# A change to a kernel

A Trainium2 kernel in Tile. Each change is traced through the code before it is run; then its result is given, and at the end why.

## The inputs

From the reference program:

~~~python
D_MODEL = 1024
BATCH = 1
SEQ = 512
DEPTH = 1
GRID_W = 64
CTX_LEN = 256
EPS = 1e-6
N_MOD = 6
SSD_EXPAND = 2
D_SSD = SSD_EXPAND * D_MODEL
SSD_HEADDIM = 64
SSD_HEADS = D_SSD // SSD_HEADDIM
SSD_GROUPS = 4
SSD_HPG = SSD_HEADS // SSD_GROUPS
SSD_STATE = 128
SSD_CONV = 3
SSD_CHUNK = 128
D_BC = SSD_GROUPS * SSD_STATE
D_XBC = D_SSD + 2 * D_BC
DT_MIN = 1e-3
DT_MAX = 1e-1
ATT_HEADS = 16
ATT_KV_HEADS = 4
ATT_GROUP = ATT_HEADS // ATT_KV_HEADS
ATT_HEADDIM = 64
WINDOW = 128
ATT_BLOCK = 128
D_Q = ATT_HEADS * ATT_HEADDIM
D_KV = ATT_KV_HEADS * ATT_HEADDIM
ROPE_BASE = 10000.0
D_FF = 2816
FFN_CONV = 3
N_BRANCH = 2
Z0 = 0
XBC0 = Z0 + D_SSD
DT0 = XBC0 + D_XBC
Q0 = DT0 + 2 * SSD_HEADS
K0 = Q0 + D_Q
V0 = K0 + D_KV
G0 = V0 + D_KV
D_IN = G0 + N_BRANCH * D_MODEL
kernel_name = 'hybrid_ssd_swa_convffn_dit_block'
_drawn_inputs = setup_inputs
def setup_inputs(seed: int = 0) -> dict:
    key = jax.random.key(seed)
    ks = jax.random.split(key, 24)
    f32 = jnp.float32
    def nrm(k, shape, scale):
        return jax.random.normal(k, shape, f32) * scale
    dt0 = jnp.exp(jax.random.uniform(ks[10], (DEPTH, 2, SSD_HEADS), f32,
                                     math.log(DT_MIN), math.log(DT_MAX)))
    return {
        'x': nrm(ks[0], (BATCH, SEQ, D_MODEL), 1.0),
        'c': nrm(ks[1], (BATCH, D_MODEL), 1.0),
        'ctx': nrm(ks[2], (BATCH, CTX_LEN, D_MODEL), 1.0),
        'c_ctx': nrm(ks[3], (D_MODEL,), 1.0),
        'w_mod': nrm(ks[4], (DEPTH, D_MODEL, N_MOD * D_MODEL), 0.5 * D_MODEL ** -0.5),
        'b_mod': nrm(ks[5], (DEPTH, N_MOD * D_MODEL), 0.01),
        'norm1_g': 1.0 + nrm(ks[6], (DEPTH, D_MODEL), 0.05),
        'norm2_g': 1.0 + nrm(ks[7], (DEPTH, D_MODEL), 0.05),
        'w_in': nrm(ks[8], (DEPTH, D_MODEL, D_IN), D_MODEL ** -0.5),
        'ssd_conv_w': nrm(ks[9], (DEPTH, SSD_CONV, D_XBC), SSD_CONV ** -0.5),
        'ssd_conv_b': nrm(ks[11], (DEPTH, D_XBC), 0.01),
        'ssd_dt_bias': dt0 + jnp.log(-jnp.expm1(-dt0)),
        'ssd_a_log': jnp.log(jax.random.uniform(ks[12], (DEPTH, 2, SSD_HEADS), f32, 1.0, 16.0)),
        'ssd_d': 1.0 + nrm(ks[13], (DEPTH, SSD_HEADS), 0.1),
        'ssd_norm_g': 1.0 + nrm(ks[14], (DEPTH, D_SSD), 0.05),
        'w_o_ssd': nrm(ks[15], (DEPTH, D_SSD, D_MODEL), D_SSD ** -0.5),
        'w_o_att': nrm(ks[16], (DEPTH, D_Q, D_MODEL), D_Q ** -0.5),
        'att_sink': nrm(ks[17], (DEPTH, ATT_HEADS), 0.5),
        'w_out': nrm(ks[18], (DEPTH, D_MODEL, D_MODEL), D_MODEL ** -0.5),
        'w_up': nrm(ks[19], (DEPTH, D_MODEL, 2 * D_FF), D_MODEL ** -0.5),
        'ffn_conv_w': nrm(ks[20], (DEPTH, FFN_CONV, 2 * D_FF), FFN_CONV ** -0.5),
        'ffn_conv_b': nrm(ks[21], (DEPTH, 2 * D_FF), 0.01),
        'w_down': nrm(ks[22], (DEPTH, D_FF, D_MODEL), D_FF ** -0.5),
        'final_g': 1.0 + nrm(ks[23], (D_MODEL,), 0.05),
    }
def setup_inputs(seed=0):
    import zlib
    import numpy as np
    out = dict(_drawn_inputs(seed))
    spreads = {}
    factors = {'ctx': 3.87,
     'b_mod': 5.243,
     'norm1_g': 4.355,
     'norm2_g': 3.575,
     'ssd_conv_b': 23.441,
     'ssd_d': 55.552,
     'ssd_norm_g': 6.632,
     'att_sink': 8.0,
     'ffn_conv_b': 8.0}
    for name, (base, spread) in spreads.items():
        noise = np.random.default_rng([zlib.crc32(name.encode()), seed]).standard_normal(out[name].shape)
        drawn = base * np.exp(spread * noise) if base else spread * noise
        out[name] = __import__('jax').numpy.asarray(drawn.astype(out[name].dtype))
    for name, factor in factors.items():
        out[name] = (out[name] * factor).astype(out[name].dtype)
    return out
~~~

## The kernel

This version passes the check below. Parts that the changes do not touch are left out, as marked.

~~~python
from contextlib import ExitStack
import numpy as np
import concourse.bass as bass
import concourse.tile as tile
from concourse import bacc, bass_utils, mybir
from concourse._compat import with_exitstack
F32 = mybir.dt.float32
F32R = mybir.dt.float32r
U8 = mybir.dt.uint8
AF = mybir.ActivationFunctionType
ALU = mybir.AluOpType
AX = mybir.AxisListType
PSUM = bass.MemoryType.PSUM
DRAM = bass.MemoryType.DRAM
P = 128
D = 1024
L = 512
LC = 256
KT = D // P
EPS = 1e-6
NFF = 22
NEG = -1e30
V_BMOD = 0
V_N1 = 48
V_N2 = 56
V_FG = 64
V_SG = 72
V_CW = 88
V_CB = 160
V_FW = 184
V_FB = 316
NV = 360
def raw(ap):
    return ap.bitcast(F32)
# ... lines 35 to 64 left out
):
    nc = tc.nc
    V, S, G, T = nc.vector, nc.scalar, nc.gpsimd, nc.tensor
    cpool = ctx.enter_context(tc.tile_pool(name="cpool", bufs=1))
    wpool = ctx.enter_context(tc.tile_pool(name="wpool", bufs=2))
    hpool = ctx.enter_context(tc.tile_pool(name="hpool", bufs=1))
    tpool = ctx.enter_context(tc.tile_pool(name="tpool", bufs=2))
    dpool = ctx.enter_context(tc.tile_pool(name="dpool", bufs=1, space=DRAM))
    banks_ = {}
    def psum_pools(**sizes):
        if banks_:
            banks_["s"].close()
        s = banks_["s"] = ExitStack()
        for name, (n, w) in sizes.items():
            pool = s.enter_context(tc.tile_pool(name="p" + name, bufs=n, space=PSUM, reuse_waits="tile"))
            banks_[name] = pool, w
    def bank(name):
        pool, w = banks_[name]
        return pool.tile([P, 512 * w], F32, tag=name, name=name)
    psum_pools(acc=(3, 1), mis=(5, 1))
    ctx.callback(lambda: banks_["s"].close())
    def dump(name, ap):
        if dbg is not None and name in dbg:
            nc.sync.dma_start(dbg[name], ap)
    def accb():
        return bank("acc")
    def misb():
        return bank("mis")
    TMP = {"ta": 3, "tb": 2, "tc": 2, "te": 2, "tm": 1}
    def tmp(tag):
        return tpool.tile([P, 512], F32, tag=tag, name=tag, bufs=TMP[tag])
# ... lines 96 to 110 left out
    for i in range(24):
        src["x", i] = wx[i], 1024
    for i in range(2 * NFF):
        src["up", i] = wup[i], 1024
    def load_raw(key):
        a, n = src[key]
        r = wpool.tile([P, 1024], F32, tag="raw", name="wraw", bufs=3)
        nc.sync.dma_start(r[:, :n], a)
        return r, n
    def split(r, n, hi, lo):
        S.copy(hi[:, :n], r[:, :n])
        V.tensor_tensor(lo[:, :n], r[:, :n], raw(hi[:, :n]), ALU.subtract)
    def load(key):
        r, n = load_raw(key)
        if key[0] == "m":
            return r
        hi = wpool.tile([P, 1024], F32R, tag="whi", name="whi", bufs=2)
        lo = wpool.tile([P, 1024], F32R, tag="wlo", name="wlo", bufs=2)
        split(r, n, hi, lo)
        return hi, lo
    def run(prog, ahead=1):
        seq = [k for keys, _ in prog for k in keys]
        have, nload, nuse = {}, 0, 0
        for keys, fn in prog:
            nuse += len(keys)
            while nload < min(nuse + ahead, len(seq)):
                have[seq[nload]] = load(seq[nload])
                nload += 1
            fn(*[have.pop(k) for k in keys])
    def weave(a, b):
        r, n, m = [], len(a), len(b)
        for i in range(n):
            r.append(a[i])
            r += b[i * m // n : (i + 1) * m // n]
        return r
    BETWEEN = []
    def gemm(targets, w, nk=KT, m=P, k0=0, first=True, last=True, ks=None):
        hi, lo = w
        for k in range(nk) if ks is None else ks:
            wh, wl = hi[:, k * m : (k + 1) * m], lo[:, k * m : (k + 1) * m]
            a, b = first and k == 0, last and k == nk - 1
            for ps, xh, xl in targets:
                T.matmul(ps, wh, xh[:, k0 + k, :], start=a, stop=False)
                T.matmul(ps, wh, xl[:, k0 + k, :], start=False, stop=False)
            for ps, xh, xl in targets:
                T.matmul(ps, wl, xh[:, k0 + k, :], start=False, stop=b)
            if BETWEEN and k % 3 == 1:
                BETWEEN.pop(0)()
    ident = cpool.tile([P, P], F32, name="ident")
    vec = cpool.tile([P, NV], F32, name="vec")
    ccs = cpool.tile([P, KT, 2], F32, name="ccs")
    bcs = cpool.tile([P, 48], F32, name="bcs")
    nsink = cpool.tile([P, 16], F32, name="nsink")
    dtv = cpool.tile([64, 2], F32, name="dtv")
    sel = cpool.tile([P, P], U8, name="sel")
    ones = cpool.tile([P, P], F32, name="ones")
    rmsc = cpool.tile([P, 2], F32, name="rmsc")
    phalf = cpool.tile([P, 4], F32, name="phalf")
    csil = cpool.tile([P, KT, 2], F32, name="csil")
    half = cpool.tile([P, NV - V_CW], F32, name="half")
    a1 = cpool.tile([P, KT, 2], F32, name="a1")
    s1 = cpool.tile([P, KT, 2], F32, name="s1")
    bp1 = cpool.tile([P, KT], F32, name="bp1")
    mod2 = cpool.tile([P, 32], F32, name="mod2")
    ta_d = dpool.tile([8, P, L], F32, name="ta_d")
    ts_d = dpool.tile([8, P, L], F32, name="ts_d")
    zs_d = dpool.tile([16, P, L], F32, name="zs_d")
    ao_d = dpool.tile([8, P, L], F32, name="ao_d")
    yz_d = dpool.tile([16, P, L], F32, name="yz_d")
    cs_d = dpool.tile([64, L], F32, name="cs_d")
    tt_d = dpool.tile([64, 4], F32, name="tt_d")
    def col(base, i):
        return vec[:, base + i : base + i + 1]
    def hcol(base, i):
        return half[:, base - V_CW + i : base - V_CW + i + 1]
    def rms_sums(ps, part, nblk, c, first, last):
        for i in range(nblk):
            T.matmul(
                ps[:, i : i + 1], part[:, i * P : (i + 1) * P], rmsc[:, c : c + 1],
                start=first and i == 0, stop=last, skip_group_check=True,
            )
    def rms_root(ps, nblk, eps):
        rs = cpool.tile([P, 4], F32, tag="rs", name="rs", bufs=2)
        ms = cpool.tile([P, 4], F32, tag="ms", name="ms", bufs=2)
        V.tensor_scalar_add(ms[:, :nblk], ps[:, :nblk], eps)
        G.tensor_tensor(rs[:, :nblk], ms[:, :nblk], phalf[:, :nblk], ALU.pow)
        return rs
    def rms_spread(rs, nblk, late=False):
        pb = misb()
        for i in range(nblk):
            m = T.transpose(pb[:, i * P : (i + 1) * P], rs[:, i : i + 1].to_broadcast([P, P]), ident)
            if i == 0 and late:
                tc.keep_in_program_order(m)
        return pb
    def rms_finish(ps, nblk, eps):
        return rms_spread(rms_root(ps, nblk, eps), nblk)
    def rms_sums_of(parts, nblk, c, eps):
        ps = misb()
        for n, part in enumerate(parts):
            rms_sums(ps, part, nblk, c, n == 0, n == len(parts) - 1)
        return rms_root(ps, nblk, eps)
    def rms_scale(parts, nblk, c, eps):
        return rms_spread(rms_sums_of(parts, nblk, c, eps), nblk)
    def in_sbuf(pb, nblk, name):
        full = hpool.tile([P, nblk * P], F32, tag="rbc%d" % nblk, name=name)
        S.copy(full, pb[:, : nblk * P])
        return full
    hlh = hpool.tile([P, KT, L], F32R, tag="hlh", name="hlh")
    hll = hpool.tile([P, KT, L], F32R, tag="hll", name="hll")
    hch = hpool.tile([P, KT, LC], F32R, tag="hch", name="hch")
    hcl = hpool.tile([P, KT, LC], F32R, tag="hcl", name="hcl")
    LAT = lambda ps: (ps[:, :L], hlh, hll)
    CTX = lambda ps: (ps[:, :LC], hch, hcl)
    ssq = hpool.tile([P, L], F32, name="ssq")
    apool = ExitStack()
    ap = apool.enter_context(tc.tile_pool(name="apool", bufs=1))
    cosb = ap.tile([P, L], F32, name="cosb")
    sinb = ap.tile([P, L], F32, name="sinb")
    winm = ap.tile([P, 896], F32, name="winm")
    banks_first = {}
    with tc.tile_pool(name="spool", bufs=1) as sp:
        xs_ = sp.tile([P, KT, L], F32, name="xsb")
        xc_ = sp.tile([P, KT, LC], F32, name="xcb")
        csil32 = sp.tile([P, KT, 32], F32, name="csil32")
        sel2 = sp.tile([P, 2], F32, name="sel2")
        def load_mod(i):
            t = sp.tile([P, 4, 256], F32, tag="wm", name="wm", bufs=5)
            nc.sync.dma_start(t, wm1[i].rearrange("p (k c) -> p k c", k=4))
            return t
        def load_w0(j):
            r = sp.tile([P, 640], F32, tag="w0", name="w0", bufs=3)
            nc.sync.dma_start(r, w0[j])
            return r
# ... lines 244 to 256 left out
        V.memset(ones, 1.0)
        S.activation(csil, ccs, AF.Tanh, scale=0.5)
        V.scalar_tensor_tensor(csil, csil, 1.0, ccs, ALU.add, ALU.mult)
        V.tensor_scalar_mul(csil, csil, 0.5)
# ... lines 261 to 263 left out
        V.tensor_scalar_add(bp1, vec[:, V_BMOD + 8 : V_BMOD + 16], 1.0)
        pmod, pkc, pq0 = accb(), accb(), accb()
        def mod(j):
            for u in range(2):
                i = 2 * j + u
                w = mod_raw.pop(i) if i in mod_raw else load_mod(i)
                for k in range(4):
                    z = slice(32 * k, 32 * k + 32)
                    T.matmul(pmod[z, 0:256], csil32[:, 4 * u + k, :], w[:, k, :], start=u == 0, stop=u == 1)
            row = tmp("tm")[:, :256]
            S.copy(row, pmod[:, 0:256])
            for i in range(2):
                T.matmul(pmod[:, 256 + 2 * i : 258 + 2 * i], row[:, i * P : (i + 1) * P], sel2, start=True, stop=True)
            V.tensor_scalar(s1[:, j, :], pmod[:, 256:258], col(V_BMOD, j), None, ALU.add)
            V.tensor_scalar(a1[:, j, :], pmod[:, 258:260], bp1[:, j : j + 1], col(V_N1, j), ALU.add, ALU.mult)
        def rms_in(x_, q, n, name):
            for k in range(KT):
                if k == 0:
                    S.activation(q, x_[:, k, :], AF.Square)
                else:
                    sq = tmp(("ta", "tb")[k % 2])[:, :n]
                    S.activation(sq, x_[:, k, :], AF.Square)
                    V.tensor_tensor(q, q, sq, ALU.add)
            return in_sbuf(rms_scale([q], n // P, 0, EPS), n // P, name)
        r_l = rms_in(xs_, ssq, L, "r_l")
        mod(0)
        r_c = rms_in(xc_, tmp("te")[:, :LC], LC, "r_c")
        pk = [misb(), misb()]
        pv = [misb(), misb(), misb()]
        W0 = {}
        def norm(j):
            hi = sp.tile([P, 640], F32R, tag="w0h", name="w0h", bufs=2)
            lo = sp.tile([P, 640], F32R, tag="w0l", name="w0l", bufs=2)
            for i, (x_, r_, hh, hl) in enumerate(((xs_, r_l, hlh, hll), (xc_, r_c, hch, hcl))):
                a, s = a1[:, j, i : i + 1], s1[:, j, i : i + 1]
                xr = x_[:, j, :]
                V.scalar_tensor_tensor(xr, xr, a, r_, ALU.mult, ALU.mult)
                S.activation(hh[:, j, :], xr, AF.Identity, bias=s)
                V.scalar_tensor_tensor(hl[:, j, :], xr, s, raw(hh[:, j, :]), ALU.add, ALU.subtract)
                if i == 0:
                    split(w0_raw.pop(j), 640, hi, lo)
            W0[j] = hi, lo
        def products(j):
            hi, lo = W0.pop(j)
            st, en = j == 0, j == KT - 1
            def stat(c, po, hh, hl, st, en, **kw):
                wh, wl = hi[:, c * P : (c + 1) * P], lo[:, c * P : (c + 1) * P]
                T.matmul(po, wh, hh[:, j, :], start=st, stop=False, **kw)
                T.matmul(po, wh, hl[:, j, :], start=False, stop=False, **kw)
                T.matmul(po, wl, hh[:, j, :], start=False, stop=en, **kw)
            def vals(t, hh, hl, c0):
                wh, wl = hi[:, 384:640], lo[:, 384:640]
                a, b = hh[:, j, c0 : c0 + P], hl[:, j, c0 : c0 + P]
                po = pv[t // 2][:, (t % 2) * 256 : (t % 2) * 256 + 256]
                T.matmul(po, a, wh, start=st and t % 2 == 0, stop=False, skip_group_check=True)
                T.matmul(po, a, wl, start=False, stop=False, skip_group_check=True)
                T.matmul(po, b, wh, start=False, stop=en, skip_group_check=True)
# ... lines 321 to 348 left out
    def z_step(i):
        def fn(w):
            ps = accb()
            gemm([LAT(ps)], w)
            t = tmp("tb")
            S.activation(t, ps, AF.Tanh, scale=0.5)
            o = tmp("te")
            V.scalar_tensor_tensor(o, t, 1.0, ps, ALU.add, ALU.mult)
            nc.sync.dma_start(zs_d[i], o)
        return [("z", i)], fn
    def g_step(i):
        def fn(w):
            ps = accb()
            gemm([LAT(ps)], w)
            t = tmp("tb")
            S.activation(t, ps, AF.Tanh, scale=0.5)
            nc.sync.dma_start((ts_d if i < 8 else ta_d)[i % 8], t)
        return [("g", i)], fn
# ... lines 367 to 369 left out
        def fn(r):
            if kk == 0:
                macc[0] = tmp("tm")
            acc = macc[0]
            for u in range(2):
                k = 2 * kk + u
                sc = csil[:, k, 0:1]
                if k == 0:
                    V.tensor_scalar_mul(acc, r[:, 0:512], sc)
                else:
                    V.scalar_tensor_tensor(acc, r[:, u * 512 : u * 512 + 512], sc, acc, ALU.mult, ALU.add)
            if kk == 3:
                ps = misb()
                for c in range(4):
                    T.matmul(ps[:, c : c + 1], acc[:, c * P : (c + 1) * P], ones[:, 0:1], start=True, stop=True)
                z = slice(4 * cg, 4 * cg + 4)
                V.tensor_tensor(mod2[:, z], ps[:, 0:4], vec[:, V_BMOD + 16 + 4 * cg : V_BMOD + 20 + 4 * cg], ALU.add)
        return [("m", i)], fn
    a2pool = ExitStack()
    a2p = a2pool.enter_context(tc.tile_pool(name="a2pool", bufs=1, reuse_waits="tile"))
    att_pool = ExitStack()
    att = att_pool.enter_context(tc.tile_pool(name="attpool", bufs=1, side="right")).tile([P, 8, L], F32, name="att")
    khi = a2p.tile([P, 4, 768], F32R, name="khi")
    klo = a2p.tile([P, 4, 768], F32R, name="klo")
    vst = a2p.tile([P, 6, 4, P], F32R, name="vst")
    def rope(ps, scale):
        sw = tmp("ta")
        for d, s in ((0, 32), (32, 0), (64, 96), (96, 64)):
            S.activation(sw[d : d + 32, :], ps[s : s + 32, :], AF.Copy, scale=scale)
        r = tmp("tb")
        V.scalar_tensor_tensor(r, ps, scale, cosb, ALU.mult, ALU.mult)
        V.tensor_tensor(sw, sw, sinb, ALU.mult)
        V.tensor_tensor(r, r, sw, ALU.add)
        return r
    def split_k(r, t, lo, hi):
        n = hi - lo
        for u in range(2):
            a, j = 64 * u, 2 * t + u
            for b in (0, 64):
                S.copy(khi[b : b + 64, j, lo:hi], r[a : a + 64, :n])
                V.tensor_tensor(klo[b : b + 64, j, lo:hi], r[a : a + 64, :n], raw(khi[b : b + 64, j, lo:hi]), ALU.subtract)
    def keys(t):
        split_k(rope(pk[t], -0.125), t, 0, L)
        rc = tmp("tc")
        S.activation(rc[:, :LC], pkc[:, t * LC : (t + 1) * LC], AF.Copy, scale=-0.125)
        split_k(rc, t, L, 768)
    Q = {}
    def q_split(ps, t):
        r = rope(ps, 1.0)
        for u in range(2):
            a, b = 64 * u, 64 - 64 * u
            q = a2p.tile([P, L], F32R, tag="q", name="q", bufs=7)
            S.copy(q[a : a + 64, :], r[a : a + 64, :])
            V.tensor_tensor(q[b : b + 64, :], r[a : a + 64, :], raw(q[a : a + 64, :]), ALU.subtract)
            Q[2 * t + u] = q
    def values(t):
        pv_ = pv[t // 2][:, (t % 2) * 256 : (t % 2) * 256 + 256].rearrange("p (h d) -> p h d", h=4)
        S.copy(vst[:, t, :, 0:64], pv_)
        V.tensor_tensor(vst[:, t, :, 64:128], pv_, raw(vst[:, t, :, 0:64]), ALU.subtract)
    def q_step(t):
        def fn(w):
            ps = accb()
            gemm([LAT(ps)], w)
            q_split(ps, t)
        return [("q", t)], fn
# ... lines 435 to 443 left out
    def block(j, b):
        k0, k1 = max(b - 1, 0) * P, min(b + 2, 4) * P
# ... lines 446 to 450 left out
        mneg = a2p.tile([P, 4], F32, tag="mneg", name="mneg", bufs=2)
        den = a2p.tile([P, 4], F32, tag="den", name="den", bufs=2)
        pts = []
        for i in range(4):
# ... lines 455 to 465 left out
            p = a2p.tile([P, 640], F32, tag="p", name="p", bufs=7)
# ... lines 467 to 473 left out
        es = a2p.tile([P, 4], F32, tag="es", name="es", bufs=2)
# ... lines 475 to 481 left out
        for c, t in enumerate(order):
# ... lines 483 to 485 left out
            pth = a2p.tile([P, L], F32R, tag="pth", name="pth", bufs=2)
            ptl = a2p.tile([P, L], F32R, tag="ptl", name="ptl", bufs=2)
# ... lines 488 to 499 left out
    F = {}
# ... lines 501 to 513 left out
    tabp = bpool.enter_context(tc.tile_pool(name="tabp", bufs=1, reuse_waits="tile"))
    TA = tabp.tile([P, 4, P], F32, name="TA")
    TB = tabp.tile([P, 4, P], F32, name="TB")
    TC = tabp.tile([P, 4, 64], F32, name="TC")
    eT = tabp.tile([P, 64, 4], F32, name="eT")
    epool = ExitStack()
    ep = epool.enter_context(tc.tile_pool(name="epool", bufs=1, reuse_waits="tile"))
    atth = ep.tile([P, 8, L], F32R, name="atth")
    attl = ep.tile([P, 8, L], F32R, name="attl")
    def dt_tables(w):
# ... lines 524 to 526 left out
        v = ep.tile(shp, F32, tag="d0", name="dv")
        e = ep.tile(shp, F32, tag="d1", name="de")
        u = ep.tile(shp, F32, tag="d2", name="du")
        u2 = ep.tile(shp, F32, tag="d3", name="du2")
        S.activation(v[:, :L], pl[:64, :L], AF.Identity, bias=dtv[:, 0:1])
        S.activation(v[:, L:], pc[:64, :LC], AF.Identity, bias=dtv[:, 0:1])
        nA = cpool.tile([64, 1], F32, name="nA")
# ... lines 534 to 536 left out
        S.activation(e, e, AF.Exp, scale=-1.0)
# ... lines 538 to 548 left out
        ln = ep.tile([64, L], F32, tag="d4", name="dln")
        V.tensor_scalar(ln, dt[:, :L], 2.0 ** -60, None, ALU.max)
        S.activation(ln, ln, AF.Ln)
        deep = ep.tile([64, L], U8, tag="d5", name="ddeep")
        V.tensor_scalar(deep, v[:, :L], -40.0, None, ALU.is_lt)
        V.copy_predicated(ln, deep, v[:, :L])
        la, cs = e, u
# ... lines 556 to 563 left out
        tt = cpool.tile([64, 6], F32, name="tt")
# ... lines 565 to 568 left out
        tb = cpool.tile([P, 256], F32, name="tb")
        nc.sync.dma_start(tb, tt_d.rearrange("a b -> (a b)").partition_broadcast(P))
        S.activation(eT.rearrange("p a b -> p (a b)"), tb, AF.Exp)
        sa = ep.tile([P, 768], F32, tag="d6", name="dsa")
        sb = ep.tile([P, L], F32, tag="d7", name="dsb")
# ... lines 574 to 587 left out
        ps = misb()
# ... lines 589 to 591 left out
        ps = misb()
# ... lines 593 to 595 left out
        ps = misb()
# ... lines 597 to 599 left out
    def att_split():
        for k in range(8):
            S.copy(atth[:, k, :], att[:, k, :])
            V.tensor_tensor(attl[:, k, :], att[:, k, :], raw(atth[:, k, :]), ALU.subtract)
    def oa_step(o):
        def fn(w):
            ps = accb()
            gemm([(ps, atth, attl)], w)
            t = tmp("te")
            S.copy(t, ps)
            nc.sync.dma_start(ao_d[o], t)
        return [("oa", o)], fn
# ... lines 612 to 615 left out
    bp = bpool.enter_context(tc.tile_pool(name="bpool", bufs=1, reuse_waits="tile"))
    def conv_half(ps, n, base_w, base_b, i, stride, o):
        S.activation(o[:, :n], ps[:, :n], AF.Identity, scale=hcol(base_w, stride + i), bias=hcol(base_b, i))
        V.scalar_tensor_tensor(o[:, 1:n], ps[:, 0 : n - 1], hcol(base_w, i), o[:, 1:n], ALU.mult, ALU.add)
        V.scalar_tensor_tensor(o[:, 0 : n - 1], ps[:, 1:n], hcol(base_w, 2 * stride + i), o[:, 0 : n - 1], ALU.mult, ALU.add)
    def conv_silu(ps, n, i, o):
        a = tmp("ta")
        conv_half(ps, n, V_CW, V_CB, i, 24, a)
        t = tmp("tb")
        S.activation(t[:, :n], a[:, :n], AF.Tanh)
        V.scalar_tensor_tensor(o[:, :n], t[:, :n], 1.0, a[:, :n], ALU.add, ALU.mult)
    def flat(a):
        return a.rearrange("p a b -> p (a b)")
    def h8(a):
        return a.rearrange("p (h d) -> p h d", h=8)
    def bc64(a):
        return a.unsqueeze(2).to_broadcast([P, 8, 64])
    GR = [{} for _ in range(4)]
    TURN = []
    def turn():
        for t, n, put in TURN:
            ps = misb()
            for c in range(n):
                T.transpose(ps[:, c * P : (c + 1) * P], t[:, c * P : (c + 1) * P], ident)
            put(ps)
        TURN.clear()
    def proj_steps(g):
        d = GR[g]
        def b_fn(w):
            d["xs"] = bp.tile([P, 4, 512], F32, tag="xs", name="xs", bufs=2)
            d["xsc"] = bp.tile([P, 2, 512], F32, tag="xsc", name="xsc", bufs=1)
            d["Bkc"] = bp.tile([P, 2, P], F32, tag="Bkc", name="Bkc", bufs=2)
            d["Bk"] = bp.tile([P, 4, P], F32, tag="Bk", name="Bk", bufs=2)
            d["BT"] = bp.tile([P, L], F32, tag="BT", name="BT", bufs=2)
# ... lines 650 to 658 left out
        def c_fn(w):
            d["CT"] = bp.tile([P, L], F32, tag="CT", name="CT", bufs=2)
            pl = accb()
            gemm([LAT(pl)], w)
            turn()
            conv_silu(pl, L, 20 + g, d["CT"])
# ... lines 665 to 686 left out
    def ssd_steps(g):
        d = GR[g]
        def weigh(x, c, w):
            xw = bp.tile([P, 512], F32, tag="xw", name="xw", bufs=2)
            V.tensor_tensor(h8(xw), h8(x[:, c, :]), bc64(w), ALU.mult)
            return xw
        def new_state(dr):
            return bp.tile([P, 512], F32, tag="st%d" % dr, name="st", bufs=4 if dr else 2)
        def weigh_in(dr, c):
            z0 = 32 * dr + 8 * g
            return weigh(d["xs"], c, TA[:, c, 64 + z0 : 72 + z0])
        def advance(s, dr, c, xw):
            z0 = 32 * dr + 8 * g
            ps = misb()
            T.matmul(ps, d["Bk"][:, c, :], xw, start=True, stop=True)
            n = new_state(dr)
            G.tensor_tensor(h8(n), h8(s), bc64(eT[:, z0 : z0 + 8, c]), ALU.mult)
            V.tensor_tensor(n, n, ps, ALU.add)
            return n
        def states():
            d["Sb"] = [None] * 4
            def weigh_ctx(dr):
                z = slice(32 * dr + 8 * g, 32 * dr + 8 * g + 8)
                d["xw"] = [weigh(d["xsc"], c, TC[:, c, z]) for c in range(2)]
            def sum_ctx(dr):
                ps = misb()
                for c in range(2):
                    T.matmul(ps, d["Bkc"][:, c, :], d["xw"][c], start=c == 0, stop=c == 1)
                n = new_state(dr)
                S.copy(n, ps)
                if dr:
                    d["Sb"][3] = n
                else:
                    d["Sf"] = n
            def first():
                turn()
                weigh_ctx(1)
            def second():
                sum_ctx(1)
                weigh_ctx(0)
            def third():
                sum_ctx(0)
                d["xw"] = weigh_in(1, 3)
            def back(c):
                d["Sb"][c - 1] = advance(d["Sb"][c], 1, c, d["xw"])
                if c > 1:
                    d["xw"] = weigh_in(1, c - 1)
            BETWEEN.extend([first, second, third] + [lambda c=c: back(c) for c in (3, 2, 1)])
            d["y"] = bp.tile([P, 4, 512], F32, tag="y", name="y", bufs=1)
        def chunk_in(c):
            fb = []
            for dr in range(2):
                f = bp.tile([P, 8, P], F32, tag="fb", name="fb", bufs=4)
# ... lines 740 to 742 left out
                nc.sync.dma_start(f, a)
                fb.append(f)
            cb = misb()
            tok = slice(c * P, (c + 1) * P)
            T.matmul(cb[:, :P], d["BT"][:, tok], d["CT"][:, tok], start=True, stop=True)
            cbd = bp.tile([P, 1], F32, tag="cbd", name="cbd", bufs=2)
            junk = bp.tile([P, P], F32, tag="junk", name="junk", bufs=1)
            V.tensor_tensor_reduce(
                junk, cb[:, :P], ident, op0=ALU.mult, op1=ALU.add, scale=1.0, scalar=0.0, accum_out=cbd
            )
            coef = bp.tile([P, 8], F32, tag="coef", name="coef", bufs=2)
            V.scalar_tensor_tensor(coef, TB[:, c, 96 + 8 * g : 104 + 8 * g], cbd, bcs[:, 8 * g : 8 * g + 8], ALU.mult, ALU.add)
            d["E"], d["coef"] = [], coef
            for q in range(2):
                E = bp.tile([P, 4, P], F32, tag="E", name="E", bufs=3)
                eb = misb()
                F4 = fb[0][:, 4 * q : 4 * q + 4, :]
                for u in range(4):
# ... lines 761 to 767 left out
                V.tensor_tensor(E, E, cb[:, :P].unsqueeze(1).to_broadcast([P, 4, P]), ALU.mult)
                d["E"].append(E)
        def chunk_out(c):
            xs, y, coef = d["xs"], d["y"], d["coef"]
            tok = slice(c * P, (c + 1) * P)
            parts = []
            for dr, s in ((0, d["Sf"]), (1, d["Sb"][c])):
                ps = misb()
                T.matmul(ps, d["CT"][:, tok], s, start=True, stop=True)
                z0 = 32 * dr + 8 * g
                t = tmp("te")
                V.tensor_tensor(h8(t), h8(ps), bc64(TB[:, c, z0 : z0 + 8]), ALU.mult)
                parts.append(t)
            yd = misb()
            for h in range(8):
                T.matmul(
                    yd[:, h * 64 : (h + 1) * 64], d["E"][h // 4][:, h % 4, :], xs[:, c, h * 64 : (h + 1) * 64],
                    start=True, stop=True,
                )
            dx = bp.tile([P, 512], F32, tag="tf", name="dx", bufs=1)
            G.tensor_tensor(h8(dx), h8(xs[:, c, :]), bc64(coef), ALU.mult)
            G.tensor_tensor(dx, dx, parts[1], ALU.add)
            G.tensor_tensor(dx, dx, parts[0], ALU.add)
            V.tensor_tensor(y[:, c, :], yd, dx, ALU.add)
            if c < 3:
                d["Sf"] = advance(d["Sf"], 0, c, weigh_in(0, c))
        def gate():
# ... lines 795 to 797 left out
            for ct in range(4):
                i = 4 * g + ct
                zt = bp.tile([P, L], F32, tag="zs", name="zs", bufs=2)
                nc.sync.dma_start(zt, zs_d[i])
                ps = misb()
                for c in range(4):
                    T.transpose(ps[:, c * P : (c + 1) * P], y[:, c, ct * P : (ct + 1) * P], ident)
                yz = bp.tile([P, 512], F32, tag="tg", name="yz", bufs=2)
                V.tensor_tensor(yz, ps, zt, ALU.mult)
                nc.sync.dma_start(yz_d[i], yz)
                if i == 0:
                    S.activation(ssq, yz, AF.Square)
                else:
                    sq = bp.tile([P, 512], F32, tag="th", name="sq", bufs=1)
                    S.activation(sq, yz, AF.Square)
                    G.tensor_tensor(ssq, ssq, sq, ALU.add)
        r = [([], states)]
        for c in range(4):
# ... lines 816 to 819 left out
    for g in range(4):
        s = ssd_steps(g)
        f = fill[n2 + g : n2 + 1 + g]
        b = proj_steps(g + 1) if g < 3 else fill[n2 + 4 : n3]
        m = msteps[2 * g : 2 * g + 2]
        prog += s[0:1] + f + b[0:1] + s[1:2] + m[0:1] + b[1:2]
        for c in range(4):
            prog += s[2 + 2 * c : 4 + 2 * c] if c < 3 else s[8:9]
            prog += b[2 + c : 3 + c]
            if c == 1:
# ... lines 830 to 834 left out
    cp = c1pool.enter_context(tc.tile_pool(name="c1pool", bufs=1, reuse_waits="tile"))
    ldt = [cp.tile([P, L], F32, name="ld%d" % i) for i in range(3)]
    yh, yl = [None] * 4, [None] * 4
    for i, n in ((0, "h"), (3, "h"), (0, "l"), (1, "h"), (1, "l"), (2, "h"), (2, "l"), (3, "l")):
        (yh if n == "h" else yl)[i] = cp.tile([P, 4, L], F32R, name="y%s%d" % (n, i))
    def y_split():
        for k in range(16):
            t = tmp("ta") if k < 4 else ldt[k % 3] if k % 6 < 3 else cp.tile([P, L], F32, tag="ld", name="ld", bufs=3)
            nc.sync.dma_start(t, yz_d[k])
            h, l = yh[k // 4][:, k % 4, :], yl[k // 4][:, k % 4, :]
            S.activation(h, t, AF.Copy, scale=col(V_SG, k))
            V.scalar_tensor_tensor(l, t, col(V_SG, k), raw(h), ALU.mult, ALU.subtract)
    mh = hpool.tile([P, 8, L], F32R, tag="hlh", name="mh")
    ml = hpool.tile([P, 8, L], F32R, tag="hll", name="ml")
    def os_step(o):
        def fn(w0, w1):
            ld = []
            for i, s in enumerate((ts_d, ta_d, ao_d)):
                t = ldt[i] if o % 2 else cp.tile([P, L], F32, tag="ld", name="ld", bufs=3)
                nc.sync.dma_start(t, s[o])
                ld.append(t)
            ts, ta, ao = ld
            if o > 1:
                gates(ts, ta, ao)
            ps = accb()
            for u in range(4):
                gemm([(ps, yh[u], yl[u])], (w0, w1)[u // 2], k0=-4 * (u % 2), first=u == 0, last=u == 3, ks=range(4 * (u % 2), 4 * (u % 2) + 4))
            if o == 0:
                rs = rms_sums_of([ssq], 4, 1, 4.0 * EPS)
                F["os"] = lambda: merge(ps, ts, ta, ao, o)
                F["rm"] = rs
                return
            if o == 1:
                F["rs"] = in_sbuf(rms_spread(F["rm"], 4, late=True), 4, "r_s")
                F["os"]()
            merge(ps, ts, ta, ao, o)
        def gates(ts, ta, ao):
            V.scalar_tensor_tensor(ao, ta, 1.0, ao, ALU.add, ALU.mult)
            V.scalar_tensor_tensor(ts, ts, 1.0, F["rs"], ALU.add, ALU.mult)
        def merge(ps, ts, ta, ao, o):
            if o < 2:
                gates(ts, ta, ao)
            u = tmp("tb")
            V.tensor_tensor(u, ps, ts, ALU.mult)
            V.tensor_tensor(u, u, ao, ALU.add)
            S.copy(mh[:, o, :], u)
            V.tensor_tensor(ml[:, o, :], u, raw(mh[:, o, :]), ALU.subtract)
            if o == 0:
                dump("merged", u)
        return [("os", 2 * o), ("os", 2 * o + 1)], fn
    x1 = [hpool.tile([P, 4, L], F32, tag=t, name="x1") for t in ("hch", "hcl")]
    q2 = hpool.tile([P, L], F32, name="q2")
    g1h = cpool.tile([P, 8], F32, name="g1h")
    a2 = cpool.tile([P, 8], F32, name="a2")
    def vectors():
        V.scalar_tensor_tensor(a2, mod2[:, 16:24], 1.0, vec[:, V_N2 : V_N2 + 8], ALU.add, ALU.mult)
    HL = L // 2
    HALF = [slice(0, HL), slice(HL, L)]
    def add_square(q, x, o):
        if o == 0:
            S.activation(q, x, AF.Square)
        else:
            sq = tmp("tc")
            S.activation(sq, x, AF.Square)
            V.tensor_tensor(q, q, sq, ALU.add)
    def half_gemm(ps, xh, xl, z, ws, split):
        n, nk = 0, sum(split)
        for (wh, wl), m in zip(ws, split):
            for k in range(m):
                c = slice(k * P, (k + 1) * P)
                h, l = xh[:, n, z], xl[:, n, z]
                T.matmul(ps[:, :HL], wh[:, c], h, start=n == 0, stop=False)
                T.matmul(ps[:, :HL], wh[:, c], l, start=False, stop=False)
                T.matmul(ps[:, :HL], wl[:, c], h, start=False, stop=n == nk - 1)
                n += 1
    def half_sums(pf, q, u):
        rms_sums(pf[:, 2 * u : 2 * u + 2], q[:, HALF[u]], 2, 0, u == 0, False)
    def half_norm(pf, parts, u):
        for n, x in enumerate(parts):
            sq = tmp("tc")[:, :HL]
            S.activation(sq, x, AF.Square)
            rms_sums(pf[:, 2 * u : 2 * u + 2], sq, 2, 0, False, n == len(parts) - 1)
        return rms_finish(pf[:, 2 * u : 2 * u + 2], 2, EPS)
    def out_step(o):
        def fn(w):
            xt = tmp("te")
            nc.sync.dma_start(xt, xT[o // 2, :, (o % 2) * L : (o % 2 + 1) * L])
            ps = accb()
            gemm([(ps, mh, ml)], w)
            if o == 0:
                V.tensor_scalar_mul(g1h, mod2[:, 0:8], 0.5)
            xo = x1[o // 4][:, o % 4, :]
            V.scalar_tensor_tensor(xo, ps, g1h[:, o : o + 1], xt, ALU.mult, ALU.add)
            add_square(q2, xo, o)
        return [("out", o)], fn
    def out_last(w6, w7):
        xt = [tmp("te") for _ in range(2)]
        for i in range(2):
            nc.sync.dma_start(xt[i], xT[3, :, i * L : (i + 1) * L])
        F["pf"] = misb()
        F["r2"] = []
        for u, z in enumerate(HALF):
            for i, w in enumerate((w6, w7)):
                ps = accb()
                half_gemm(ps, mh, ml, z, [w], [8])
                if i == 0:
                    half_sums(F["pf"], q2, u)
                V.scalar_tensor_tensor(x1[1][:, 2 + i, z], ps[:, :HL], g1h[:, 6 + i : 7 + i], xt[i][:, z], ALU.mult, ALU.add)
            F["r2"].append(half_norm(F["pf"], [x1[1][:, 2 + i, z] for i in range(2)], u))
    h2h = hpool.tile([P, KT, L], F32R, tag="hlh", name="h2h")
    h2l = hpool.tile([P, KT, L], F32R, tag="hll", name="h2l")
    def norm2_k(k, u):
        a, s, z = a2[:, k : k + 1], mod2[:, 8 + k : 9 + k], HALF[u]
        xr = tmp("tb")[:, :HL]
        V.scalar_tensor_tensor(xr, x1[k // 4][:, k % 4, z], a, F["r2"][u][:, :HL], ALU.mult, ALU.mult)
        S.activation(h2h[:, k, z], xr, AF.Identity, bias=s)
        V.scalar_tensor_tensor(h2l[:, k, z], xr, s, raw(h2h[:, k, z]), ALU.add, ALU.subtract)
    def close_c1():
        c1pool.close()
        c2pool = ctx.enter_context(tc.tile_pool(name="c2pool", bufs=1, reuse_waits="tile"))
        F["h"] = c2pool.tile([P, NFF, L], F32R, name="fh")
        F["l"] = c2pool.tile([P, NFF, L], F32R, name="fl")
    def up_first(pa, pb, t):
        a = tmp("ta")
        conv_half(pa, L, V_FW, V_FB, t, 44, a)
        th = tmp("tb")
        S.activation(th, a, AF.Tanh)
        V.scalar_tensor_tensor(a, th, 1.0, a, ALU.add, ALU.mult)
        return a
    def up_second(a, pb, t):
        b = tmp("tc")
        i = NFF + t
        S.activation(b, pb, AF.Identity, scale=col(V_FW, 44 + i), bias=col(V_FB, i))
        V.scalar_tensor_tensor(b[:, 1:], pb[:, :-1], col(V_FW, i), b[:, 1:], ALU.mult, ALU.add)
        V.scalar_tensor_tensor(b[:, :-1], pb[:, 1:], col(V_FW, 88 + i), b[:, :-1], ALU.mult, ALU.add)
        V.tensor_tensor(a, a, b, ALU.mult)
        S.copy(F["h"][:, t, :], a)
        V.tensor_tensor(F["l"][:, t, :], a, raw(F["h"][:, t, :]), ALU.subtract)
    def up_step(t):
        def fn(wa, wb):
            pa, pb = accb(), accb()
            if t == 0:
                for u, z in enumerate(HALF):
                    for k in range(KT):
                        norm2_k(k, u)
                        for ps, (wh, wl) in ((pa, wa), (pb, wb)):
                            c, st, en = slice(k * P, (k + 1) * P), u == 0 and k == 0, k == KT - 1
                            kw = dict(skip_group_check=True)
                            T.matmul(ps[:, z], wh[:, c], h2h[:, k, z], start=st, stop=False, **kw)
                            T.matmul(ps[:, z], wh[:, c], h2l[:, k, z], start=False, stop=False, **kw)
                            T.matmul(ps[:, z], wl[:, c], h2h[:, k, z], start=False, stop=en, **kw)
                a = up_first(pa, pb, t)
            else:
                gemm([(pa, h2h, h2l)], wa)
                a = up_first(pa, pb, t)
                gemm([(pb, h2h, h2l)], wb)
            up_second(a, pb, t)
        return [("up", t), ("up", NFF + t)], fn
    q3 = hpool.tile([P, L], F32, tag="q2", name="q3")
    def down_step(o):
        def fn(*w):
            ps = accb()
            for i, n in ((0, 8), (1, 8), (2, 6)):
                gemm([(ps, F["h"], F["l"])], w[i], nk=n, k0=8 * i, first=i == 0, last=i == 2)
            xo = x1[o // 4][:, o % 4, :]
            V.scalar_tensor_tensor(xo, ps, mod2[:, 24 + o : 25 + o], xo, ALU.mult, ALU.add)
            add_square(q3, xo, o)
        return [("dn", 3 * o + i) for i in range(3)], fn
    def down_last(*w):
        pf = misb()
        for u in range(2):
            half_sums(pf, q3, u)
        scaled = {}
        for i, c in enumerate((5, 6)):
            scaled[c] = tmp("te")[:, :HL]
            S.activation(scaled[c], x1[1][:, c % 4, HALF[1]], AF.Copy, scale=col(V_FG, c))
        for u, z in enumerate(HALF):
            ps = accb()
            half_gemm(ps, F["h"], F["l"], z, w, [8, 8, 6])
            xo = x1[1][:, 3, z]
            V.scalar_tensor_tensor(xo, ps[:, :HL], mod2[:, 31:32], xo, ALU.mult, ALU.add)
            r3 = half_norm(pf, [xo], u)
            if u:
                r3s = tmp("tc")[:, :HL]
                S.copy(r3s, r3[:, :HL])
            for cs in ((0, 1), (2, 3), (4,), (5, 6), (7,)):
                t = tmp("ta").rearrange("p (a b) -> p a b", a=2)
                for v, c in enumerate(cs):
                    if u and c in scaled:
                        G.tensor_tensor(t[:, v, :], scaled[c], r3s, ALU.mult)
                    else:
                        V.scalar_tensor_tensor(
                            t[:, v, :], x1[c // 4][:, c % 4, z], col(V_FG, c), r3[:, :HL], ALU.mult, ALU.mult
                        )
                n = len(cs)
                nc.sync.dma_start(out[cs[0] * P : (cs[0] + n) * P, z].rearrange("(a p) t -> p a t", a=n), t[:, :n, :])
    run(
        [([], y_split)]
        + fill[n3:]
        + [os_step(o) for o in range(2)]
        + weave([os_step(o) for o in range(2, 8)], msteps[8:18])
        + weave([out_step(o) for o in range(6)], msteps[18:24])
        + [([], vectors)]
        + [([("out", 6), ("out", 7)], out_last), ([], close_c1)]
        + weave([up_step(t) for t in range(NFF)], msteps[24:])
        + [down_step(o) for o in range(7)]
        + [([("dn", 21 + i) for i in range(3)], down_last)]
    )
def _cols(w, cols):
    n = len(cols) // P
    k = w.shape[0] // P
    return np.ascontiguousarray(w[:, cols].reshape(k, P, n, P).transpose(2, 1, 0, 3).reshape(n, P, k * P))
def _per_channel(v):
    return v.reshape(-1, P).T
# ... lines 1049 to 1051 left out
):
# ... lines 1053 to 1057 left out
    q0 = dt0 + 64
    k0, v0, g0 = q0 + 1024, q0 + 1280, q0 + 1536
    half = np.r_[0:16, 32:48, 16:32, 48:64]
    perm = lambda base, heads: np.concatenate([base + 64 * h + half for h in range(heads)])
    A = np.arange
    d = {}
    d["xT"] = ca(x[0].T.reshape(4, 2, P, L).transpose(0, 2, 1, 3).reshape(4, P, 2 * L))
    d["ctxT"] = ca(ctx[0].T.reshape(2, 4, P, LC).transpose(0, 2, 1, 3).reshape(2, P, 4 * LC))
    d["cc"] = ca(np.stack([c[0], c_ctx], 1).reshape(KT, P, 2).transpose(1, 0, 2))
    cw, fw = f(ssd_conv_w)[0], f(ffn_conv_w)[0]
    d["vecs"] = ca(
# ... lines 1069 to 1078 left out
    d["bc"] = ca(np.concatenate([f(ssd_d)[0], f(att_sink)[0]]))
    d["wm1"] = ca(w_mod[:, :2048].reshape(2, 4, P, 2, KT, P).transpose(4, 0, 2, 1, 3, 5).reshape(16, P, 1024))
    d["wm2"] = ca(w_mod[:, 2048:].reshape(4, 2, P, 8, 512).transpose(3, 0, 2, 1, 4).reshape(8, 4, P, 1024))
    d["wq"] = _cols(w_in, perm(q0, 16))
    d["w0"] = ca(w_in[:, np.r_[perm(k0, 4), perm(q0, 2), v0:g0]].reshape(KT, P, 640))
    d["wdt"] = ca(w_in[:, dt0:q0].reshape(KT, P, 64).transpose(1, 0, 2).reshape(P, 512))
    d["wx"] = _cols(w_in, A(xbc0, dt0))
    d["wz"] = _cols(w_in, A(z0, xbc0))
# ... lines 1087 to 1089 left out
    d["wout"] = _cols(w_out, A(1024))
    d["wup"] = _cols(w_up, A(2 * NFF * P))
    d["wdn"] = _cols(w_down, A(1024))
    d["ident_d"] = np.eye(P, dtype=np.float32)
# ... lines 1094 to 1097 left out
    d["cos_d"] = ca(np.tile(cos, (4, 1)))
    d["sin_d"] = ca(np.tile(np.concatenate([-sin, sin]), (2, 1)))
# ... lines 1100 to 1105 left out
def kernel(**inputs):
    arrays = pack(**inputs)
    nc = bacc.Bacc("TRN2", target_bir_lowering=False, num_devices=1)
    aps = {k: nc.dram_tensor(k, a.shape, mybir.dt.from_np(a.dtype), kind="ExternalInput").ap() for k, a in arrays.items()}
    out = nc.dram_tensor("out", (D, L), F32, kind="ExternalOutput").ap()
    with tile.TileContext(nc) as tc:
        tile_hybrid_layer(tc, out=out, **aps)
    nc.finalize()
    res = bass_utils.run_bass_kernel_spmd(nc, [arrays], core_ids=[0])
    return np.ascontiguousarray(res.results[0]["out"].T)[None]
~~~

## The check

Each version is built for the chip and then run in the instruction-level simulator with its race detector on. The run must end, and the outputs must be finite and agree with the reference within bounds. A version can fail by a data race, a semaphore race, a deadlock, NaN or inf, wrong values, a read of memory that it has not written, or a refusal by the build. The simulator fills memory that was never written with NaN and refuses most reads of bytes that still belong to an earlier tile. Tile gives a tile its slot at its first write; tiles of one tag take their slots in the order in which the code first writes them, while other ready work may be reordered; a deadlock over slots is found when the kernel is built. The race detector takes semaphore waits and drains, with what follows from them, as order. Queue order serves between TensorE's matmuls and transposes, except in the row-tile case below; on another engine it does not order a compute instruction's write after an earlier compute instruction's read, whatever the distance. It also counts as data races, when nothing orders them, two engines on one PSUM bank and 32-partition quadrant, reads included; two matmuls from different row tiles of one tiling mode into one bank and quadrant; and two Pool instructions in which different Q7 cores both read or both write the same 16 partitions, the cores being counted from each operand's start partition. A wait on an engine's compute instruction covers its earlier compute instructions. Most reads of SBUF or PSUM bytes last written under another tensor's name are refused, padding included.

## Change 1, to the kernel above

~~~diff
--- before.py
+++ after.py
@@ -897,7 +897,7 @@
             sq = tmp("tc")
             S.activation(sq, x, AF.Square)
             V.tensor_tensor(q, q, sq, ALU.add)
-    def half_gemm(ps, xh, xl, z, ws, split):
+    def half_gemm(ps, xh, xl, z, ws, split, after={}):
         n, nk = 0, sum(split)
         for (wh, wl), m in zip(ws, split):
             for k in range(m):
@@ -906,15 +906,21 @@
                 T.matmul(ps[:, :HL], wh[:, c], h, start=n == 0, stop=False)
                 T.matmul(ps[:, :HL], wh[:, c], l, start=False, stop=False)
                 T.matmul(ps[:, :HL], wl[:, c], h, start=False, stop=n == nk - 1)
+                if n in after:
+                    after[n]()
                 n += 1
     def half_sums(pf, q, u):
         rms_sums(pf[:, 2 * u : 2 * u + 2], q[:, HALF[u]], 2, 0, u == 0, False)
-    def half_norm(pf, parts, u):
-        for n, x in enumerate(parts):
-            sq = tmp("tc")[:, :HL]
-            S.activation(sq, x, AF.Square)
-            rms_sums(pf[:, 2 * u : 2 * u + 2], sq, 2, 0, False, n == len(parts) - 1)
-        return rms_finish(pf[:, 2 * u : 2 * u + 2], 2, EPS)
+    def half_squares(parts):
+        r = []
+        for x in parts:
+            r.append(tmp("tc")[:, :HL])
+            S.activation(r[-1], x, AF.Square)
+        return r
+    def half_root(pf, sqs, u):
+        for n, sq in enumerate(sqs):
+            rms_sums(pf[:, 2 * u : 2 * u + 2], sq, 2, 0, False, n == len(sqs) - 1)
+        return rms_root(pf[:, 2 * u : 2 * u + 2], 2, EPS)
     def out_step(o):
         def fn(w):
             xt = tmp("te")
@@ -931,16 +937,23 @@
         xt = [tmp("te") for _ in range(2)]
         for i in range(2):
             nc.sync.dma_start(xt[i], xT[3, :, i * L : (i + 1) * L])
-        F["pf"] = misb()
+        pf = F["pf"] = misb()
         F["r2"] = []
-        for u, z in enumerate(HALF):
-            for i, w in enumerate((w6, w7)):
-                ps = accb()
-                half_gemm(ps, mh, ml, z, [w], [8])
-                if i == 0:
-                    half_sums(F["pf"], q2, u)
-                V.scalar_tensor_tensor(x1[1][:, 2 + i, z], ps[:, :HL], g1h[:, 6 + i : 7 + i], xt[i][:, z], ALU.mult, ALU.add)
-            F["r2"].append(half_norm(F["pf"], [x1[1][:, 2 + i, z] for i in range(2)], u))
+        def root():
+            F["rs2"] = half_root(pf, F["sq2"], 0)
+        def spread():
+            F["r2"].append(rms_spread(F["rs2"], 2))
+        with tc.manual_schedule(engines={mybir.EngineType.PE}):
+            for u, z in enumerate(HALF):
+                for i, w in enumerate((w6, w7)):
+                    ps = accb()
+                    half_gemm(ps, mh, ml, z, [w], [8], {} if u == 0 else {1: spread} if i else {4: root})
+                    if i == 0:
+                        half_sums(pf, q2, u)
+                    V.scalar_tensor_tensor(
+                        x1[1][:, 2 + i, z], ps[:, :HL], g1h[:, 6 + i : 7 + i], xt[i][:, z], ALU.mult, ALU.add
+                    )
+                F["sq2"] = half_squares([x1[1][:, 2 + i, z] for i in range(2)])
     h2h = hpool.tile([P, KT, L], F32R, tag="hlh", name="h2h")
     h2l = hpool.tile([P, KT, L], F32R, tag="hll", name="h2l")
     def norm2_k(k, u):
@@ -974,15 +987,20 @@
         def fn(wa, wb):
             pa, pb = accb(), accb()
             if t == 0:
-                for u, z in enumerate(HALF):
-                    for k in range(KT):
-                        norm2_k(k, u)
-                        for ps, (wh, wl) in ((pa, wa), (pb, wb)):
-                            c, st, en = slice(k * P, (k + 1) * P), u == 0 and k == 0, k == KT - 1
-                            kw = dict(skip_group_check=True)
-                            T.matmul(ps[:, z], wh[:, c], h2h[:, k, z], start=st, stop=False, **kw)
-                            T.matmul(ps[:, z], wh[:, c], h2l[:, k, z], start=False, stop=False, **kw)
-                            T.matmul(ps[:, z], wl[:, c], h2h[:, k, z], start=False, stop=en, **kw)
+                with tc.manual_schedule(engines={mybir.EngineType.PE}):
+                    for u, z in enumerate(HALF):
+                        for k in range(KT):
+                            norm2_k(k, u)
+                            if u == 0 and k == 3:
+                                F["rs2"] = half_root(F["pf"], F["sq2"], 1)
+                            if u == 0 and k == 5:
+                                F["r2"].append(rms_spread(F["rs2"], 2))
+                            for ps, (wh, wl) in ((pa, wa), (pb, wb)):
+                                c, st, en = slice(k * P, (k + 1) * P), u == 0 and k == 0, k == KT - 1
+                                kw = dict(skip_group_check=True)
+                                T.matmul(ps[:, z], wh[:, c], h2h[:, k, z], start=st, stop=False, **kw)
+                                T.matmul(ps[:, z], wh[:, c], h2l[:, k, z], start=False, stop=False, **kw)
+                                T.matmul(ps[:, z], wl[:, c], h2h[:, k, z], start=False, stop=en, **kw)
                 a = up_first(pa, pb, t)
             else:
                 gemm([(pa, h2h, h2l)], wa)
@@ -1004,16 +1022,9 @@
         pf = misb()
         for u in range(2):
             half_sums(pf, q3, u)
-        scaled = {}
-        for i, c in enumerate((5, 6)):
-            scaled[c] = tmp("te")[:, :HL]
-            S.activation(scaled[c], x1[1][:, c % 4, HALF[1]], AF.Copy, scale=col(V_FG, c))
-        for u, z in enumerate(HALF):
-            ps = accb()
-            half_gemm(ps, F["h"], F["l"], z, w, [8, 8, 6])
-            xo = x1[1][:, 3, z]
-            V.scalar_tensor_tensor(xo, ps[:, :HL], mod2[:, 31:32], xo, ALU.mult, ALU.add)
-            r3 = half_norm(pf, [xo], u)
+        scaled, r = {}, {}
+        def finish(u, r3):
+            z = HALF[u]
             if u:
                 r3s = tmp("tc")[:, :HL]
                 S.copy(r3s, r3[:, :HL])
@@ -1028,6 +1039,22 @@
                         )
                 n = len(cs)
                 nc.sync.dma_start(out[cs[0] * P : (cs[0] + n) * P, z].rearrange("(a p) t -> p a t", a=n), t[:, :n, :])
+        def root():
+            r["s"] = half_root(pf, r["sq"], 0)
+        def spread():
+            finish(0, rms_spread(r["s"], 2))
+        for i, c in enumerate((5, 6)):
+            scaled[c] = tmp("te")[:, :HL]
+            S.activation(scaled[c], x1[1][:, c % 4, HALF[1]], AF.Copy, scale=col(V_FG, c))
+        with tc.manual_schedule(engines={mybir.EngineType.PE}):
+            for u, z in enumerate(HALF):
+                ps = accb()
+                half_gemm(ps, F["h"], F["l"], z, w, [8, 8, 6], {5: root, 11: spread} if u else {})
+                xo = x1[1][:, 3, z]
+                V.scalar_tensor_tensor(xo, ps[:, :HL], mod2[:, 31:32], xo, ALU.mult, ALU.add)
+                r["sq"] = half_squares([xo])
+            r["s"] = half_root(pf, r["sq"], 1)
+            finish(1, rms_spread(r["s"], 2))
     run(
         [([], y_split)]
         + fill[n3:]
~~~

### Trace

1. Hunks in order.
 - `half_gemm` gains `after={}`, a callback run after block `n`.
 - `half_norm` becomes `half_squares` (tag `tc`, ACT) and `half_root` (sums into `pf`, then tags `ms` and `rs`).
 - `out_last`: PE is put under `tc.manual_schedule`. Half 0's `root` runs inside half 1's first gemm at n=4, and `spread` inside its second gemm at n=1. Half 1's root is left open.
 - `up_step(0)`: PE under `manual_schedule`. Half 1's root is at k=3 and its spread at k=5.
 - `down_last`: the output part becomes `finish(u, r3)`. PE is under `manual_schedule`. Half 0's root and spread are at n=5 and n=11 of half 1's gemm, and the tail handles half 1. Tags `te`, `tc`, `ta`, `acc`, `mis`, `whi` and `wlo` are involved.

2. Python binding. `{} if u == 0 else {1: spread} if i else {4: root}` gives {} for half 0, {4: root} for (u=1, i=0) and {1: spread} for (1,1). `root` reads `F["sq2"]` while it still holds half 0's list, because it is reassigned only after i=1 of half 1. `F["r2"]` has one entry before `norm2_k(0, 0)` and a second from k=5, before `norm2_k(0, 1)`. In `down_last`, `r["sq"]` is half 0's at n=5 and `r["s"]` is set before n=11; n reaches 21. Every name is bound before use.

3. Written bits in `pf` (`out_last`). Does a second start clear a partial sum? `half_sums(pf, q2, 0)` starts at column 0 only. The Trainium skill states that this clears the bits over the whole bank for the quadrants written. Columns 1, 2 and 3 then overwrite at their first matmul. New order on PE: columns 0-1 from q2, columns 0-1 from the two `sq` tiles (root), columns 2-3 from q2, and columns 2-3 at k=3 of `up_step`. No later start touches that bank. In `down_last` both `half_sums` precede everything else, with one start. The sums come out the same as before.

4. Bank conflict: `V.tensor_scalar_add(ms, ps[:, :2], eps)` reads `pf` while later sums write columns 2-3 of it. Both are accesses to one tile, so the dependency tracking orders the two engines by bank. The gemm beside it writes an `acc` tile, which is another bank. No race there.

5. `tc` has two slots. `half_squares` for half 0 fills both, and root at n=4 reads both. Half 1's squares then need those slots, after root in PE order, and are read at k=3. `up_second` takes `tc` later. `rs` and `ms` have two slots each: half 0's `rs` is read at the spread, half 1's takes the other. This holds.

6. PE in program order over `out_last`. At (1,0), n=4, PE waits for ACT's squares, which need V's results of both half-0 gemms, all earlier on PE. The weights are `w6` and `w7`: two tiles in the two slots of `whi` and of `wlo`, both written before any matmul needs them. The lookahead load `("up", 0)` writes a third `whi`, but nothing in `out_last` reads it; ACT and V are not named in `engines`, so their other ready work may pass it. Four `acc` tiles over the printed three banks: the fourth waits on V's read of the first. No cycle.

7. PE order over `up_step(0)`. Two weight tiles, `wa` and `wb`, in two slots. `h2h` takes `mh`'s slot after the last `out_last` gemm, earlier on PE. At k=3 PE needs half 1's squares, which depend on those finished gemms. At k=5 PE needs V's and Pool's root. `pf` and both spread banks also came from `mis` in the earlier form. No cycle.

8. PE order over `down_last`. Its keys are `[("dn", 21 + i) for i in range(3)]`, so `load` makes three pairs, each by
 `hi = wpool.tile([P, 1024], F32R, tag="whi", name="whi", bufs=2)`, and `wlo` the same with `bufs=2`. Can three weights be live in two slots? `half_gemm(ps, F["h"], F["l"], z, w, [8, 8, 6], ...)` runs once per half over all three:
 - half 0: n=0..7 read w[0], n=8..15 read w[1], n=16..21 read w[2];
 - half 1: the same again, n=0..7 from w[0], n=8..15 from w[1], n=16..21 from w[2].

9. Slots by hand. Let dn21 hold slot A and dn22 slot B. dn23's first write, `S.copy(hi[:, :n], r[:, :n])` in `split`, needs A or B released. A release depends on all accessors of its tile. For dn21 the last is half 1's n=7; for dn22 it is half 1's n=15. Neither is released by half 0's matmuls. Older `dn` tiles do not help: the two slots are exactly those dn21 and dn22 occupy.

10. How could the earlier form run? Half 0 and half 1 use separate `accb()` banks, so half 1's matmuls with w[0] and w[1] did not depend on half 0's n=16..21. The scheduler was free to issue half 1's n=0..7 before half 0's n=16, which releases slot A and lets dn23 be written. So the earlier code needed a reordering on PE.

11. The new code wraps both halves in `with tc.manual_schedule(engines={mybir.EngineType.PE}):`. Taken by its name and argument, PE instructions inside keep the written order. Then:
 - PE stops at half 0, n=16, waiting for dn23's `hi`;
 - dn23's `S.copy` waits for the release of dn21 or dn22;
 - that release waits for half 1's n=7 or n=15, which stand behind half 0's n=16 on PE.
 This is a cycle on every schedule.

12. Would a looser reading avoid it? With free order among gemm matmuls, half 1's n=0..7 could still go first, and root's sums at n=5 could be delayed. That would need the context not to fix PE's order, while the placement of callbacks at n=5 and n=11 suggests that it does. The definition of the context is not printed, so this is the remaining uncertainty.

13. Remaining places. `finish(0)` reads x1 half 0, including c=7, written by V after half 0's gemm. `scaled` is used only for u=1, and `r3s` takes a `tc` slot freed by root 0. Pool's `G.tensor_tensor` reads SBUF only. No value changes are found.

14. Weighing. Sums, bits, banks and bindings hold. The one fault is the slot cycle in `down_last`: three weight tiles, each read in both halves, in two slots, with PE pinned to program order. Deadlocks over slots are found when the kernel is built, so the forecast is a deadlock reported by the build's scheduling, before any value is computed.

Verdict before the run: it deadlocks (chance of passing: 7 in 100).

### Result

The version deadlocked.

~~~text
DeadlockException: Deadlock detected!
Tile whi_11169 (needed by I-11171, InstTensorCopy from kernel.py::121) is waiting for a slot of tag 'whi' (without tag= or offset=, a tile's tag is its name) of pool 'wpool' (bufs=2); all of that tag's slots are held by whi_11086, whi_11163.
If the tiles on a line above must be live at the same time, raise bufs= for their tag or give some of them another tag.
  line 1138, in kernel: with tile.TileContext(nc) as tc:
~~~

## Trying a fix

Steps 9 and 11 found it: `whi_11169` is dn23's `hi`, I-11171 its `S.copy`, and `whi_11086` and `whi_11163` are dn21 and dn22. The repair must pin an order that finishes dn21 in both halves before half 0 reads dn23, within two slots.

~~~diff
--- before.py
+++ after.py
@@ -898,9 +898,12 @@
             S.activation(sq, x, AF.Square)
             V.tensor_tensor(q, q, sq, ALU.add)
-    def half_gemm(ps, xh, xl, z, ws, split, after={}):
+    def half_gemm(ps, xh, xl, z, ws, split, after={}, part=range(NFF)):
         n, nk = 0, sum(split)
         for (wh, wl), m in zip(ws, split):
             for k in range(m):
                 c = slice(k * P, (k + 1) * P)
+                if n not in part:
+                    n += 1
+                    continue
                 h, l = xh[:, n, z], xl[:, n, z]
                 T.matmul(ps[:, :HL], wh[:, c], h, start=n == 0, stop=False)
@@ -1048,7 +1051,11 @@
             S.activation(scaled[c], x1[1][:, c % 4, HALF[1]], AF.Copy, scale=col(V_FG, c))
         with tc.manual_schedule(engines={mybir.EngineType.PE}):
+            pair = [accb(), accb()]
+            half_gemm(pair[0], F["h"], F["l"], HALF[0], w, [8, 8, 6], {}, range(16))
+            half_gemm(pair[1], F["h"], F["l"], HALF[1], w, [8, 8, 6], {}, range(8))
             for u, z in enumerate(HALF):
-                ps = accb()
-                half_gemm(ps, F["h"], F["l"], z, w, [8, 8, 6], {5: root, 11: spread} if u else {})
+                ps = pair[u]
+                rest = range(8, NFF) if u else range(16, NFF)
+                half_gemm(ps, F["h"], F["l"], z, w, [8, 8, 6], {13: root, 19: spread} if u else {}, rest)
                 xo = x1[1][:, 3, z]
                 V.scalar_tensor_tensor(xo, ps[:, :HL], mod2[:, 31:32], xo, ALU.mult, ALU.add)
~~~

Half 1's n=0..7 now precede half 0's n=16, so dn21's slots free and dn23 can be written. Each half still covers n=0..21 once, with one start and one stop, in its own bank; two of the three `acc` banks are live. No SBUF is added. Root and spread still fall inside half 1's gemm, after half 0's squares. The remaining risk is a second deadlock or race that the first hid, since the definition of `manual_schedule` is not printed. Chance of passing: 85 in 100.

The patched version passed the check.

The run confirms that the new order builds and that the outputs agree with the reference; it was not run on a chip. The patch cures the fault, but half 0's last six blocks now stand behind half 1's first eight, and half 0's root and spread have n=8..21 of half 1 beside them, no longer n=0..21. The sentence before the patch, "must pin an order that finishes dn21", is too strong: finishing dn22 in both halves before the first read of dn23 would free a slot too.

## Why change 1 failed

The message shows that a first write waits while all slots of its tag are held. It follows that under a pinned order at least one of the holding tiles must have its last reader ahead of the first reader of the waiting tile. The kernel before the change has the same double read in `down_last`. It had no `manual_schedule` there, so the scheduler was free to put half 1's n=0..7, on its own `accb()` bank, before half 0's n=16; since that version builds with two slots, it must have done so.

On a chip. The build stops while the instructions are being ordered, so no program exists and nothing reaches a chip.

The trace in hindsight. Steps 9 and 11 decided it, and both hold. Step 11 rested on a reading of `manual_schedule`, whose definition is not printed. The deadlock agrees with that reading, and so does the pass of the patched version, which kept the context and changed where the blocks and callbacks stand in it. That leaves little of step 12's doubt. The pass also agrees with steps 6 and 7, which found no cycle in `out_last` and `up_step(0)`.

To carry over. When a change pins an engine's instructions to written order, count the tiles of each tag read in that stretch and check that each one's last reader comes before the first reader of the tile that takes its slot.
